# A change to a kernel

A Trainium2 kernel in raw Bass. Each change is traced through the code before it is run; then its result is given, and at the end why.

## The inputs

From the reference program:

~~~python
D_MODEL = 1024
BATCH = 1
SEQ = 128
DEPTH = 2
DEC_BATCH = 1
DEC_SEQ = 256
PAST_LEN = 128
GRID_W = 64
D_CONV = 512
CONV_K = 31
N_HEADS = 8
QK_NOPE = 64
QK_ROPE = 32
QK_DIM = QK_NOPE + QK_ROPE
V_DIM = 64
Q_LORA = 256
KV_LORA = 128
N_GROUPS = 4
EXPERTS_PER_GROUP = 4
N_EXPERTS = N_GROUPS * EXPERTS_PER_GROUP
TOP_K_IN_GROUP = 2
D_EXPERT = 256
ROPE_BASE = 10000.0
Q_BLOCK = 128
EPS = 1e-6
IN_W = 2 * D_CONV + Q_LORA + KV_LORA + QK_ROPE + 2 * D_MODEL
kernel_name = 'hybrid_conv_mla_hmoe_diffusion_step'
~~~

The reference program's inputs, by name, type and shape:

~~~text
x_prompt: float32 [1, 128, 1024]
x_sample: float32 [1, 256, 1024]
cache_ckv: float32 [1, 2, 128, 128]
cache_krope: float32 [1, 2, 128, 32]
c: float32 [1, 1024]
c_ctx: float32 [1024]
w_ada: float32 [2, 1024, 6144]
b_ada: float32 [2, 6144]
norm1: float32 [2, 1024]
w_in: float32 [2, 1024, 3488]
q_lora_norm: float32 [2, 256]
w_uq: float32 [2, 256, 768]
kv_lora_norm: float32 [2, 128]
w_ukv: float32 [2, 128, 1024]
q_norm: float32 [2, 96]
k_norm: float32 [2, 96]
w_o: float32 [2, 512, 1024]
conv_dw: float32 [2, 31, 512]
conv_dw_b: float32 [2, 512]
conv_ln_g: float32 [2, 512]
conv_ln_b: float32 [2, 512]
w_pw2: float32 [2, 512, 1024]
w_out: float32 [2, 1024, 1024]
norm2: float32 [2, 1024]
w_group: float32 [2, 1024, 4]
b_group: float32 [2, 4]
w_expert: float32 [2, 1024, 16]
b_expert: float32 [2, 16]
w1: float32 [2, 16, 1024, 256]
w3: float32 [2, 16, 1024, 256]
w2: float32 [2, 16, 256, 1024]
~~~

## The kernel

This version passes the check below. Parts that the changes do not touch are left out, as marked.

~~~python
from contextlib import ExitStack
import numpy as np
import concourse.bass as bass
from concourse import mybir
F32 = mybir.dt.float32
I32 = mybir.dt.int32
F32R = mybir.dt.float32r
ALU = mybir.AluOpType
ACT = mybir.ActivationFunctionType
AX_X = mybir.AxisListType.X
P = 128
LAYERS = 2
D = 1024
KD = D // P
# ... lines 15 to 22 left out
TAPS = 31
HALF = TAPS // 2
H, NOPE, ROPE, VD = 8, 64, 32, 64
QK = NOPE + ROPE
NF = ROPE // 4
QL, KVL = 256, 128
LAT_W = QL + KVL + ROPE
SMALL = 296
GROUPS, EPG = 4, 4
EXPERTS = GROUPS * EPG
FE = 256
EPS = 1e-6
U_CTX = HALF
U_LAT = HALF + CTX + HALF
U_W = U_LAT + LAT + HALF
Z_W = U_W - 2 * HALF
Z_LAT = CTX + HALF
UNIT = 2048
SLOTS = 6
ADA_UNITS = 6 * D * KD // UNIT
# ... lines 43 to 49 stand in the diff
COND_AT = 32 - 2
# ... lines 51 to 57 stand in the diff
            out += [("first", b), ("first", FIRST_STEPS + b)]
            if b < 2:
                out.append(("lat", b))
        out.append(("glu", 0))
        for c in range(1, KC):
            out += [("glu", c), next(ada)]
        out += [("uq", 0), ("ukv", 0)]
    else:
        out = [next(ada) for _ in range(ADA_AHEAD)] + [("lat", 0), ("lat", 1), next(ada)]
        for c in range(KC):
            out += [("glu", c), next(ada)]
        out += [("uq", 0), ("ukv", 0)]
    for c in range(KD):
        out += [("gate", c)] + [next(ada) for _ in range(GATE_ADAS[l][c])]
    nxt = iter(range(ADA_FIRST))
    for name in ("wo", "pw2"):
        for c in range(2):
            out += [(name, c), ("next", next(nxt))]
# ... lines 76 to 83 stand in the diff
PRE_BASE = [sum(PRE_UNITS[:l]) for l in range(LAYERS + 1)]
PAIR = 2
PAIRS = GROUPS // PAIR
PAIR_EXPERTS = PAIR * EPG
PAIR_UNITS = 3 * PAIR_EXPERTS
SPLIT = [e for e in PRE[0] if e[0] in ("lat", "glu", "gate", "wo", "pw2", "wout")]
SPLIT_AT = {e: n for n, e in enumerate(SPLIT)}
PRE_SPLITS = len(SPLIT)
EARLY_SPLITS = SPLIT_AT[("wo", 0)]
MOE_PLACES = 4
def place_of(n):
    if SPLIT_AT[("gate", 0)] <= n < EARLY_SPLITS:
        return (n - SPLIT_AT[("gate", 0)]) % 2
    return (n - EARLY_SPLITS + 2) % 3 if n >= EARLY_SPLITS else n % 3
def pair_stream():
    out = [("up", 0, 0), ("up", 0, 1)]
    for e in range(PAIR_EXPERTS - 1):
        out += [("up", e + 1, 0), ("up", e + 1, 1), ("down", e, 0)]
    return out + [("down", PAIR_EXPERTS - 1, 0)]
STREAM = pair_stream()
STREAM_AT = {e: n for n, e in enumerate(STREAM)}
_FIELDS = [("b_ada", 48), ("norm1", KD), ("norm2", KD), ("dw", KC * TAPS), ("dw_b", KC), ("ln_g", KC),
# ... lines 106 to 125 left out
def pair_steps(last):
# ... lines 127 to 138 left out
    return [(kind, n) for kind, n in out
            if not last or kind not in ("gather", "weights") and not (kind == "split" and n >= PAIR_UNITS)]
def adas_after(l, kind, c):
    n = PRE_AT[l][(kind, c)] + 1
    out = []
    while n < PRE_UNITS[l] and PRE[l][n][0] in ("ada", "next"):
# ... lines 145 to 175 left out
def pre_jobs():
    jobs = []
    def add(name, index, taker, bank=None):
        if bank is None:
            bank = add.next
            add.next = (add.next + 1) % add.banks
        jobs.append((name, index, bank, taker))
    add.next, add.banks = 1, ADA_BANK
# ... lines 184 to 210 left out
    for kind, n in attention_steps():
        if kind == "scores":
            add("s", n, "act", SCORE_BANKS[n % 3])
        elif kind == "turn":
            add("pT", n, "act" if n % 2 else "dve", TURN_BANKS[n % 3])
        elif kind == "weigh" and n % TT == TT - 1:
            add("oT", n // TT, "dve", 5 + n // TT % 2)
    add.next, add.banks = 0, ADA_BANK
# ... lines 219 to 221 left out
    for c in range(KD):
        add("pw2", c, "dve")
    for c in range(KD):
        if c == KD - 1:
            add("lrow", 0, "act", 2)
        add("wout", c, "dve", c % 2)
        if 2 <= c < HROW_EARLY + 2:
            add("hrow", c - 2, "dve", 5 + c % 2)
    add("ss", 1, "act", 3)
    add("lg", 0, "dve", 4)
    for c in range(HROW_EARLY, KD):
        add("hrow", c, "dve", 5 + c % 2 if c < KD - 1 else 0)
    add("rank", 0, "dve", 3)
    return jobs
JOBS = pre_jobs()
JOB = {(n, i): k for k, (n, i, _, _) in enumerate(JOBS)}
FULL_JOBS = [j for j in JOBS if j[0] != "o"]
FULL = {(n, i): k for k, (n, i, _, _) in enumerate(FULL_JOBS)}
TAKEN = {}
# ... lines 241 to 249 stand in the diff
    with ctx:
        def sem(name):
            return ctx.enter_context(nc.semaphore(name))
        def up32(n):
            return (n + 31) // 32 * 32
        where = [up32(nc.sbuf_base)]
        names = set()
        def place(name, n, dt=F32, at=None):
            assert name not in names
            names.add(name)
            if at is None:
                at = region(n)
            return nc.alloc_sbuf_tensor_at(name, [P, n], dt, offset=at)[:, :]
        def region(n):
            at = where[0]
            where[0] = up32(at + 4 * n)
            return at
        def v3(a, c):
            return a.rearrange("p (c n) -> p c n", c=c)
        ring = place("ring", SLOTS * UNIT)
# ... lines 270 to 274 left out
        ada_rows_at = region(ADA_COLS)
        ada_rows = place("ada_rows", ADA_COLS, at=ada_rows_at)
        places_sum = place("places_sum", PAIR * P, F32R, at=ada_rows_at)
        assert PAIR * P <= ADA_COLS
        mod = v3(place("mod", 48 * 2), 48)
# ... lines 280 to 285 left out
        assert TT * P + TT * 5 <= Z_W
# ... lines 287 to 291 left out
        counts = place("counts", 2 * LAYERS + 1, I32)
        rounds, before = counts[0:1, 0:LAYERS], counts[0:1, LAYERS:2 * LAYERS + 1]
# ... lines 294 to 306 left out
        assert CONV_PARTS * TOK + QUADS * Z_W <= CONV_DIAG * TOK and TAPS * QUAD <= 3 * TOK
        conv_at = region(KC * (U_W + Z_W) + 16)
        hrow_lo = v3(place("hrow_lo", TT * D, F32R, at=conv_at), TT)
        srow = v3(place("srow", 2 * P, F32R, at=conv_at + 4 * TT * D), 2)
        assert TT * D + 2 * P <= KC * (U_W + Z_W) + 16
# ... lines 312 to 320 left out
        o_at = q_at + 4 * UNIT
        assert o_at + 4 * UNIT <= k_at + 4 * KT * H * QK
        places_at = region(4 * UNIT)
        qT = v3(place("qT", H * TOK, at=places_at), H)
        kT = v3(place("kT", H * KEYS, at=places_at + 4 * H * TOK), H)
        w_hi = [place(f"w_hi{n}", UNIT, F32R, at=places_at + 4 * 2 * UNIT * n) for n in range(2)]
        w_lo = [place(f"w_lo{n}", UNIT, F32R, at=places_at + 4 * (2 * n + 1) * UNIT) for n in range(2)]
        w_hi.append(place("w_hi2", UNIT, F32R, at=o_at))
        w_lo.append(place("w_lo2", UNIT, F32R, at=q_at))
        w_hi.append(place("w_hi3", UNIT, F32R, at=v_at))
        w_lo.append(place("w_lo3", UNIT, F32R, at=h_hi_at + 4 * KD * TOK))
        work_at = region(3 * TOK + 2 * TOK + KEYS + 1024)
        hrow_hi = v3(place("hrow_hi", TT * D, F32R, at=work_at), TT)
        shift_flat = place("shift_parts", KD * SHIFT_ROWS, F32R, at=work_at + 4 * TT * D)
# ... lines 335 to 350 left out
        assert 2 * KD * PAIR * P <= KD * TOK + UNIT
        hs = v3(place("hs", 2 * FE, at=gates_at + 4 * (KD * TOK + UNIT)), 2)
        hm = v3(place("hm", 2 * FE, at=gates_at + 4 * (KD * TOK + UNIT + 2 * FE)), 2)
        moe_at = h_hi_at
        y_hi = [place("y_hi0", D, F32R, at=gates_at + 4 * 2 * KD * PAIR * P), place("y_hi1", D, F32R, at=moe_at)]
        y_lo = [place("y_lo0", D, F32R, at=q_at + 4 * 2 * UNIT), place("y_lo1", D, F32R, at=moe_at + 4 * D)]
        assert 2 * KD * PAIR * P + D <= KD * TOK + UNIT and 2 * UNIT + D + FE <= (TT + KT) * H * QK
        hT_hi = place("hT_hi", 2 * FE, F32R, at=moe_at + 4 * 2 * D).rearrange("p (s c n) -> p s c n", s=2, c=2)
        hT_lo = [v3(place("hT_lo0", FE, F32R, at=q_at + 4 * (2 * UNIT + D)), 2),
                 v3(place("hT_lo1", FE, F32R, at=moe_at + 4 * (KD * TOK + UNIT + TT * PAIR * P)), 2)]
        pickT = [place("pickT0", TOK, F32R, at=moe_at + 4 * (2 * D + 2 * FE)),
                 place("pickT1", TOK, F32R, at=work_at + 4 * TT * D)]
        assert 2 * D + 2 * FE + TOK <= KD * TOK and TT * D + TOK <= 3 * TOK + 2 * TOK + KEYS + 1024
        pick = v3(place("pick", TT * PAIR * P, F32R, at=moe_at + 4 * (KD * TOK + UNIT)), TT)
        assert UNIT + TT * PAIR * P + FE <= KD * TOK
        unused = place("unused", TT * LAT_W + ROPE, at=q_at + 4 * 2 * UNIT)
        assert 2 * UNIT + TT * LAT_W + ROPE <= (TT + KT) * H * QK
        assert where[0] <= nc.sbuf_usable_end
# ... lines 369 to 400 left out
        assert at[0] <= SMALL
# ... lines 402 to 412 left out
        assert rt_at[0] <= KT * ROPE
# ... lines 414 to 421 left out
        def pf(name):
            a, b = FIELD[name]
            return par[:, a:b]
        route_w = pf("route_w").rearrange("p (c n) -> p c n", c=KD)
        dw = pf("dw").rearrange("p (c n) -> p c n", c=KC)
        def slot(s, n=1):
            return ring[:, s * UNIT:(s + n) * UNIT]
# ... lines 429 to 431 left out
        par_loaded = sem("par_loaded")
# ... lines 433 to 440 left out
        adaT_full = sem("adaT_full")
        adaT_taken = sem("adaT_taken")
# ... lines 443 to 491 left out
        routed = sem("routed")
# ... lines 493 to 522 left out
        def rounds_before(eng, l):
# ... lines 524 to 526 left out
            return eng.value_load(before[0:1, l:l + 1], min_val=0, max_val=3 * PAIRS * LAYERS)
# ... lines 528 to 562 left out
        def _(sp):
# ... lines 564 to 567 left out
            for l in range(LAYERS):
# ... lines 569 to 603 left out
            total = rounds_before(sp, LAYERS)
# ... lines 605 to 608 left out
            sp.wait_ge(ckv_stored, 32 * LAYERS)
        @block.gpsimd
        def _(pool):
            pool.dma_start(par, par_in[0]).then_inc(par_loaded, 16)
            for l in range(LAYERS):
                pool.wait_ge(sq_ready, l * 2 * KD + KD)
                settle(pool)
                nc.gpsimd.memset(u[:, :, :], 0.0).then_inc(u_cleared, 1)
                pool.wait_ge(par_loaded, l * 16 + 16)
                pool.wait_ge(loaded, 32)
                nc.gpsimd.tensor_tensor(conv_diag, fold.unsqueeze(1).broadcast_to([P, TAPS, QUAD]),
                                        dw[:, 0, :].unsqueeze(2).broadcast_to([P, TAPS, QUAD]), ALU.mult
                                        ).then_inc(taps_spread, 1)
                wait_taken(pool, l, "latT", 2)
                pool.dma_start(ckv_out[l], ckvT[:, 0:CTX]).then_inc(ckv_stored, 16)
                pool.dma_start(kr_out[l], kr[:, 0, :]).then_inc(ckv_stored, 16)
                for i in range(SCORES):
                    n = CTX if score_of(i)[1] == 0 else LAT + PAST
                    pool.wait_ge(sums_inverted, l * SCORES + (i + 1))
                    nc.gpsimd.tensor_scalar(probs[i % PROBS][:, 0:n], probs[i % PROBS][:, 0:n], row_sum[:, i:i + 1], None,
                                            ALU.mult).then_inc(probs_scaled, 1)
                if l < LAYERS - 1:
                    pool.wait_ge(routed, l + 1)
                    pool.dma_start(par, par_in[l + 1]).then_inc(par_loaded, 16)
        @block.tensor
        def _(pe):
            mm = nc.tensor.matmul
            held = []
            def first(ins):
                if held:
                    ins.then_inc(held.pop(0), 1)
                return ins
            def transposes(out, srcs):
                for n, src in enumerate(srcs):
                    m = nc.tensor.transpose(out[:, n * P:(n + 1) * P], src, ident)
                    if n == 0 and len(srcs) > 1:
                        first(m)
                return m
            def product(out, lhs, rhs):
                n = len(lhs)
                for i in range(n):
                    m = mm(out, lhs[i], rhs[i], start=(i == 0), stop=(i == n - 1))
                    if i == 0 and n > 1:
                        first(m)
                return m
            def split_product(out, lhs, rhs, start=True, stop=True, await_chunk=None):
                n = len(lhs)
                for i, ((lh, ll), (rh, rl)) in enumerate(zip(lhs, rhs)):
                    if await_chunk is not None:
                        await_chunk(i)
                    for j, (a, b) in enumerate(((lh, rh), (lh, rl), (ll, rh))):
                        m = mm(out, a, b, start=(start and i == 0 and j == 0), stop=(stop and i == n - 1 and j == 2))
                        if i == 0 and j == 0:
                            first(m)
                return m
            def ada_rows_of(w, u, units):
                w = v3(w, KD)
                at = COND_AT - 2 * u
                for c in range(2):
                    for j in range(4):
                        m = mm(ps[32 * j:32 * j + 32, ADA_BANK, 0:ADA_COLS], condp[:, 2 * j + c, at:at + 32], w[:, 2 * j + c, :],
                               start=(u == 0 and c == 0), stop=(u == units - 1 and c == 1))
                        if c == 0 and j == 0:
                            first(m)
                return m
            def ada_columns(batches):
                pe.wait_ge(ada_taken, batches)
                for c in range(2):
                    m = mm(ps[:, ADA_BANK, c * 32:(c + 1) * 32], ada_rows[:, c * P:(c + 1) * P], fold, start=True, stop=True)
                    if c == 0:
                        first(m)
                m.then_inc(adaT_full, 1)
            pe.wait_ge(loaded, 32)
            pe.wait_ge(condp_ready, 1)
            for l in range(LAYERS):
# ... lines 684 to 694 left out
                def raw_unit(kind, c):
                    at = PRE_AT[l][(kind, c)]
                    pe.wait_ge(w_landed[pre_slot(l, at)], base16 + turns_in(l, at))
                    return slot(pre_slot(l, at))
                def split_unit(kind, c, chunks, width=None):
                    n = SPLIT_AT[(kind, c)]
                    wait_made(pe, base, n)
                    used = chunks * width if width else UNIT
                    hi, lo = (v3(a[place_of(n)][:, 0:used], chunks) for a in (w_hi, w_lo))
                    return lambda a, b: [(hi[:, d, a:b], lo[:, d, a:b]) for d in range(chunks)]
                def pairs(hi, lo, chunks, a, b):
                    return [(hi[:, d, a:b], lo[:, d, a:b]) for d in range(chunks)]
                def first_rows(b, k):
                    if k == 0:
                        pe.wait_ge(adaT_taken, b)
                    m = ada_rows_of(raw_unit("first", k * FIRST_STEPS + b), k, 2)
                    if k == 1:
                        m.then_inc(ada_full, 1)
                    held.append(raw_used)
                def ada(entry):
                    kind, n = entry
                    first_unit, end = ADA_PARTS[kind]
# ... lines 717 to 723 stand in the diff
                    m = ada_rows_of(w, n - first_unit, end - first_unit)
                    if n == end - 1:
                        m.then_inc(ada_full, 1)
                    held.append(raw_used)
                def square_sum():
                    out = begin("ss", 0)
                    for c in range(KD):
                        pe.wait_ge(sq_ready, l * 2 * KD + (c + 1))
                        for j in range(QUADS):
                            m = mm(out[QUAD * j:QUAD * (j + 1), 0:QTOK], ones[:, 0:QUAD],
                                   h[:, c, j * QTOK:(j + 1) * QTOK], start=(c == 0), stop=(c == KD - 1))
                            if c + j == 0:
                                first(m)
                    m.then_inc(psum_full, 1)
                def spread_root():
                    out = begin("spread")
                    pe.wait_ge(root_spread, l + 1)
                    for j in range(QUADS):
                        row = ident[:, QUAD * j:QUAD * j + 1].broadcast_to([P, P])
# ... lines 743 to 760 left out
                if l == 0:
# ... lines 762 to 765 left out
                    ada_columns(1)
                    outs = [begin("lat", t) for t in range(TT)]
                    for b in range(1, FIRST_STEPS):
                        first_rows(b, 0)
                        first_rows(b, 1)
                        ada_columns(b + 1)
# ... lines 772 to 775 left out
                else:
                    square_sum()
                    ada(PRE[l][0])
                    spread_root()
                    for e in PRE[l][1:ADA_AHEAD]:
                        ada(e)
                    outs = [begin("lat", t) for t in range(TT)]
                    for c in range(KD):
                        latent(c, outs)
                        if c == LAT_ADA:
                            for e in adas_after(l, "lat", 1):
                                ada(e)
                tokens = pairs(h_hi, h_lo, KD, 0, TOK)
                for c in range(KC):
# ... lines 790 to 794 left out
                    for e in adas_after(l, "glu", c):
                        ada(e)
# ... lines 797 to 832 left out
                for c in range(KD):
# ... lines 834 to 838 left out
                    for e in adas_after(l, "gate", c):
                        ada(e)
# ... lines 841 to 844 left out
                for n, (name, tiles) in enumerate((("qT", TT), ("kT", KT))):
# ... lines 846 to 850 left out
                    if n == 0:
# ... lines 852 to 855 left out
                        ada_columns(batches_before(l, "ada") + 1)
# ... lines 857 to 862 left out
                def turn_probs(i):
                    hd, t = score_of(i)
                    out = begin("pT", i)
                    if TURN_BANKS[i % 3] == ADA_BANK and i < 3:
                        pe.wait_ge(adaT_taken, batches_before(l, "ada") + 1)
# ... lines 868 to 892 left out
                for kind, n in attention_steps():
                    {"scores": scores, "turn": turn_probs, "weigh": weigh, "wo": wo_ahead}[kind](n)
# ... lines 895 to 902 left out
                for e in adas_after(l, "wo", 0):
                    ada(e)
                def widen(name, n, rhs, await_first=None):
                    w = split_unit(name, n, len(rhs))
                    for c in range(4):
                        out = begin(name, n * 4 + c)
                        if c == 0 and await_first is not None:
# ... lines 910 to 912 left out
                    for e in adas_after(l, name, n):
                        ada(e)
# ... lines 915 to 931 left out
                def behind_wout(c):
# ... lines 933 to 938 left out
                    if c == 6:
# ... lines 940 to 942 left out
                        if l < LAYERS - 1:
                            ada_columns(batches_before(l, "next") + 1)
# ... lines 945 to 950 left out
                    out = begin("lg")
                    wait_taken(pe, l, "lrow")
                    for t in range(TT):
                        mm(out[:, t * NR:(t + 1) * NR], lrow[:, t * P:(t + 1) * P], fold[:, 0:NR],
                           start=(t == 0), stop=False)
                    for st in range(2):
                        n = (TT + st) * NR
                        mm(out[:, n:n + NR], lrow[:, TOK + st:TOK + st + 1].broadcast_to([P, P]), fold[:, 0:NR],
                           start=False, stop=False)
                tokens = pairs(h_hi, h_lo, KD, 0, TOK)
                for c in range(KD):
                    n, half = divmod(c, 2)
                    if half == 0:
                        w = split_unit("wout", n, KD)
                    out = begin("wout", c)
                    split_product(out[:, 0:TOK], w(half * P, (half + 1) * P), tokens,
                                  await_chunk={0: sum_merged, KD - 1: last_row}.get(c)).then_inc(psum_full, 1)
                    if half == 1:
                        held.append(split_used)
# ... lines 970 to 975 stand in the diff
                for t in range(TT):
                    first(mm(out[:, t:t + 1], rs[:, t * P:(t + 1) * P], ones[:, 0:1], start=(t == 0), stop=False))
                pe.wait_ge(sq_ready, l * 2 * KD + 2 * KD)
                for t in range(TT):
                    m = mm(out[:, t:t + 1], h[:, KD - 1, t * P:(t + 1) * P], ones[:, 0:1], start=False, stop=(t == TT - 1))
                m.then_inc(psum_full, 1)
                out = ps_of("lg")
                pe.wait_ge(xa_ready, l * KD + KD)
                for t in range(TT):
                    m = mm(out[:, t * NR:(t + 1) * NR], xa[:, KD - 1, t * P:(t + 1) * P], route_w[:, KD - 1, :],
                           start=False, stop=(t == TT - 1))
# ... lines 987 to 992 stand in the diff
                for t in range(TT):
                    n = TT - t
# ... lines 995 to 1007 stand in the diff
                    for b in range(PAIR):
                        m = product(ps[:, 7, FE + b * n:FE + (b + 1) * n], [pick[:, t, b * P:(b + 1) * P].bitcast(F32) for t in range(TT)],
                                    [cwr[:, t, :] for t in range(TT)])
                    m.then_inc(cwg_full, 1)
                def place_sums(i):
                    pe.wait_ge(pick_ready, i * PAIR + (l + 1) * PAIR)
                    for t in range(TT):
                        m = mm(ps[:, 3, 0:PAIR * P], rms_rows[:, t, :], pick[:, t, :], start=(t == 0), stop=(t == TT - 1))
                        if t == 0:
                            first(m)
                    m.then_inc(ind_full, 1)
                def gather(i, quarter):
                    if quarter >= 2:
                        pe.wait_ge(hg_dve, i * QUARTERS + (quarter - 1))
                    for c in range(2):
                        out = ps[:, 4 + quarter % 2, c * PAIR * P:(c + 1) * PAIR * P]
                        f = 2 * quarter + c
                        for t in range(TT):
                            for part, src in enumerate((hrow_hi, hrow_lo)):
# ... lines 1027 to 1035 left out
                def pair_round(i, leads, last):
                    mbase = pe.snap(splits_before(pe, l, i) + PRE_SPLITS)
                    nxt = pe.snap(i + 1)
# ... lines 1039 to 1081 left out
                    def back(c, b):
# ... lines 1083 to 1085 left out
                        first(mm(out, y_hi[b][:, c * P:(c + 1) * P], pickT[b], start=(b == 0), stop=False))
# ... lines 1087 to 1094 left out
                    for e in range(PAIR_EXPERTS):
# ... lines 1096 to 1104 left out
                        elif not last:
                            pe.wait_ge(pickT_taken, i * PAIR + PAIR)
                            place_sums(nxt)
                            gather(nxt, 0)
                            gather(nxt, 1)
                        down(e)
                    if not last:
                        gather(nxt, 2)
                        gather(nxt, 3)
                        gather_weights(nxt)
# ... lines 1115 to 1119 left out
                    for c in range(BACK_EARLY, KD):
                        bank = BACK_BANKS[c]
                        if not last and bank in (7, 4, 5):
                            if bank == 7:
                                pe.wait_ge(cwg_taken, nxt + 1)
                            else:
                                pe.wait_ge(hg_dve, nxt * QUARTERS + (bank - 1))
# ... lines 1127 to 1130 left out
                    assert not held
# ... lines 1132 to 1140 left out
        def _(act):
# ... lines 1142 to 1154 left out
            for l in range(LAYERS):
# ... lines 1156 to 1162 left out
                def norm():
# ... lines 1164 to 1170 left out
                    af(rs[:, 0:QTOK], ps_of("ss", 0)[:, 0:QTOK], ACT.Sqrt, bias=eps[:, 0:1],
                       scale=1.0 / D).then_inc(taken["act"], 1)
                    hi(1 if l > 0 else 0)
                    for c in range(KD):
                        if l > 0 and c == 0 or l == 0 and c % 2 == 0:
                            act.wait_ge(layer_set, c // 2 + 1 if l == 0 else FIRST_STEPS + l)
                        act.wait_ge(xn_ready, l * KD + (c + 1))
                        for st, (a, b) in enumerate(((0, CTX), (CTX, TOK))):
                            m = af(h_hi[:, c, a:b], h[:, c, a:b], ACT.Identity, bias=mod[:, c, st:st + 1], scale=1.0)
# ... lines 1180 to 1190 left out
                chain(af(unused[:, TT * LAT_W:TT * LAT_W + ROPE], pf("cache_kr"), ACT.Square, accum_out=kr_ss[:, TT:TT + 1]))
# ... lines 1192 to 1228 left out
                af(z[:, 0, :], ps_of("csum")[:, 0:Z_W], ACT.Identity, bias=pf("dw_b")[:, 0:1]).then_inc(taken["act"], 1)
# ... lines 1230 to 1279 left out
                for c in range(KC):
                    m = af(z[:, c, :], z[:, c, :], ACT.Silu, scale=pf("ln_g")[:, c:c + 1], bias=pf("ln_b")[:, c:c + 1])
# ... lines 1282 to 1313 left out
                af(rms, ps_of("ss", 1)[:, 0:TT], ACT.Sqrt, bias=eps[:, 0:1], scale=1.0 / D).then_inc(taken["act"], 1)
# ... lines 1315 to 1335 left out
                def pair_round(i, last):
                    hi = make_hi_of(i)
                    nxt = act.snap(i + 1)
# ... lines 1339 to 1359 left out
                    for kind, n in pair_steps(last):
                        if kind == "gather":
                            if n == 0:
                                sums_placed(nxt)
                            gathered(nxt, n)
                        elif kind != "weights":
                            {"split": hi, "places": places, "gate": silu, "turn": hT, "sum": total}[kind](n)
# ... lines 1367 to 1382 left out
        def _(dve):
# ... lines 1384 to 1408 left out
            def ada_copy(batches):
                dve.wait_ge(ada_full, batches)
                copy(ada_rows, ps[:, ADA_BANK, 0:ADA_COLS]).then_inc(ada_taken, 1)
            def ada_finish(batches, out, bias, units):
                dve.wait_ge(adaT_full, batches)
                src = ps[:, ADA_BANK, 0:64].rearrange("p (c u s) -> p c u s", c=2, s=2)[:, :, 0:units, :]
                vt(out.rearrange("p (u c) s -> p c u s", c=2), src,
                   bias.rearrange("p (u c) -> p c u", c=2).unsqueeze(3).broadcast_to([P, 2, units, 2]), ALU.add
                   ).then_inc(adaT_taken, 1)
            def first_finish(b):
                dve.wait_ge(adaT_full, b + 1)
                src = ps[:, ADA_BANK, 0:64].rearrange("p (c u s) -> p c u s", c=2, s=2)[:, :, 0:2, :]
                out = mod[:, 0:2 * ADA_FIRST, :].rearrange("p (k b c) s -> p b c k s", k=2, c=2)[:, b]
                bias = const[:, C_ADA:C_ADA + 2 * ADA_FIRST].rearrange("p (k b c) -> p b c k", k=2, c=2)[:, b]
                vt(out, src, bias.unsqueeze(3).broadcast_to([P, 2, 2, 2]), ALU.add).then_inc(adaT_taken, 1)
            dve.sem_inc(split_lo, 1)
            dve.sem_inc(x_moe, KD)
            for l in range(LAYERS):
# ... lines 1427 to 1436 left out
                def gain(which, name, a=0, b=KD):
                    return stt(amp[:, which, a:b, :], mod[:, 24 * which + 8 + a:24 * which + 8 + b, :], 1.0,
                               pf(name)[:, a:b].unsqueeze(2).broadcast_to([P, b - a, 2]), ALU.add, ALU.mult)
                def first_gain(b):
                    ada_copy(b + 1)
                    first_finish(b)
                    dve.wait_ge(adaT_taken, b + 1)
# ... lines 1444 to 1457 left out
                else:
                    dve.wait_ge(adaT_taken, batches_before(l, "ada"))
# ... lines 1460 to 1483 left out
                if l > 0:
                    dve.wait_ge(layer_set, FIRST_STEPS + l)
                def below(c):
                    dve.wait_ge(h_hi_done, l * KD + (c + 1))
                    for st, (a, b) in enumerate(((0, CTX), (CTX, TOK))):
                        m = stt(h_lo[:, c, a:b], h[:, c, a:b], mod[:, c, st:st + 1],
# ... lines 1490 to 1504 left out
                mark(copy(kr[:, TT, :], pf("cache_kr")))
# ... lines 1506 to 1509 left out
                def conv_taps(chunks, n):
                    for _ in range(n):
# ... lines 1512 to 1516 left out
                        if tap == 0:
                            wait_taken(dve, l, "glu_a", c)
                            m = vs(z[:, c, :], src, dw[:, c, 0:1], pf("dw_b")[:, c:c + 1], ALU.mult, ALU.add)
# ... lines 1520 to 1528 left out
                for c in range(KC):
# ... lines 1530 to 1535 left out
                    if c == LATT_AFTER:
                        mark(copy(ckvT[:, TOK:KEYS], pf("cache_ckv")))
                        for n in range(3):
                            wait_full(dve, l, "latT", n)
                            part = pf("q_lora")[:, n:n + 1] if n < 2 else pf("kv_lora")
# ... lines 1541 to 1583 left out
                def gain_queries():
                    dve.wait_ge(dve_order, count[0])
                    for t in range(TT):
                        mark(vt(q[:, t, :, :], q[:, t, :, :], bc_row(pf("q_norm"), H), ALU.mult))
# ... lines 1588 to 1597 left out
                def gain_keys():
                    dve.wait_ge(dve_order, count[0])
                    for t in range(KT):
                        mark(vt(k[:, t, :, :], k[:, t, :, :], bc_row(pf("k_norm"), H), ALU.mult))
                steps = [None, divide_queries, gain_queries, lambda: rotate_rows(q), divide_keys, gain_keys,
                         lambda: rotate_rows(k), None]
                for c in range(KD):
                    if steps[c] is not None:
                        steps[c]()
                    conv_taps(KC, CONV_GATES[c])
                    if 8 + c < EARLY_SPLITS:
                        lo(8 + c)
                ada_copy(batches_before(l, "ada") + 1)
                assert sum(taps_done) == KC * TAPS
                wait_full(dve, l, "mean")
                for c in range(KC):
                    m = stt(z[:, c, :], ps_of("mean")[:, 0:Z_W], -1.0 / DC, z[:, c, :], ALU.mult, ALU.add)
                m.then_inc(taken["dve"], 1)
                wait_taken(dve, l, "var")
                chain(nc.vector.reciprocal(rs[:, :], rs[:, :]))
                wait_taken(dve, l, "mean")
# ... lines 1619 to 1626 stand in the diff
                    n = CTX if score_of(i)[1] == 0 else LAT + PAST
                    wait_full(dve, l, "s", i)
                    nc.vector.tensor_reduce(row_max[:, i:i + 1], ps_of("s", i)[:, 0:n], AX_X, ALU.max, negate=True
                                            ).then_inc(max_ready, 1)
                def copy_pT(i):
                    n = CTX if score_of(i)[1] == 0 else LAT + PAST
                    wait_full(dve, l, "pT", i)
                    if i >= TURNED:
                        wait_weighed(dve, l, (i - TURNED) // 2)
                    copy(probsT[:, i % TURNED, 0:n], ps_of("pT", i)[:, 0:n]).then_inc(taken["dve"], 1)
                def invert(i):
                    wait_taken(dve, l, "s", i)
                    nc.vector.reciprocal(row_sum[:, i:i + 1], row_sum[:, i:i + 1]).then_inc(sums_inverted, 1)
                def oT_rest(p):
                    dve.wait_ge(oT_hi_done, l * 4 + (p + 1))
                    lower(oT_lo[:, p, :], ps_of("oT", p)[:, 0:TOK], oT_hi[:, p, :]).then_inc(taken["dve"], 1)
                def lo_half(half):
                    n = EARLY_SPLITS
                    a, b = half * (UNIT // 2), (half + 1) * (UNIT // 2)
# ... lines 1646 to 1670 left out
                shift2 = mod[:, 3 * KD:4 * KD, :]
# ... lines 1672 to 1676 left out
                splits = iter(range(EARLY_SPLITS + 3, PRE_SPLITS))
                for c in range(KD):
# ... lines 1679 to 1681 left out
                    if c % 4 == 3:
                        lo(next(splits))
# ... lines 1684 to 1686 left out
                for c in range(KD):
# ... lines 1688 to 1693 left out
                    if c % 4 == 3:
                        if c == KD - 1:
                            finish_sum(c)
                        lo(next(splits))
# ... lines 1698 to 1703 left out
                for c in range(KD):
                    if l < LAYERS - 1 and c == KD - 2:
                        ada_copy(batches_before(l, "next") + 1)
                    if l < LAYERS - 1 and c == KD - 1:
                        ada_finish(batches_before(l, "next") + 1, mod[:, 0:2 * ADA_FIRST, :],
                                   pf("b_ada")[:, 2 * (ADA_UNITS - ADA_FIRST):2 * ADA_UNITS], ADA_FIRST)
# ... lines 1710 to 1714 left out
                    for st, (a, b) in enumerate(((0, CTX), (CTX, TOK))):
                        m = stt(x[:, c, a:b], ps_of("wout", c)[:, a:b], mod[:, 16 + c, st:st + 1], x[:, c, a:b],
# ... lines 1717 to 1748 left out
                chain(vt(lshift, src[:, TT:TT + 2, :], pf("route_b").unsqueeze(1).broadcast_to([P, 2, NR]), ALU.add))
                for t in range(TT):
                    m = stt(lg[:, t, :], src[:, t, :], inv[:, t:t + 1], lshift[:, min(t, 1), :], ALU.mult, ALU.add)
                m.then_inc(taken["dve"], 1)
                wait_taken(dve, l, "lg")
                g_lg = lg[:, :, 0:GROUPS]
                chain(nc.vector.tensor_reduce(best, g_lg, AX_X, ALU.max))
                one_hot(oh_r[:, 0:TT, :], g_lg, best).then_inc(onehot_ready, 1)
                for c in range(HROW_EARLY, KD):
                    rows_rest(c)
                dve.wait_ge(onehot_ready, l + 1)
                wait_full(dve, l, "rank")
                rank = ps_of("rank")[:, 0:(TT + 1) * 4].rearrange("p (t n) -> p t n", n=4)
                mark(vt(tie, rank[:, 0:TT, :], oh_g, ALU.mult))
                nc.vector.tensor_reduce(most[:, 0:1], rank[:, TT, :], AX_X, ALU.max).then_inc(taken["dve"], 1)
                dve.wait_ge(dve_order, count[0])
                mark(nc.vector.tensor_reduce(pos, tie, AX_X, ALU.add))
                wait_taken(dve, l, "rank")
                chain(vs(most[:, 1:2], most[:, 0:1], float(P), 1.0, ALU.is_gt, ALU.add))
                chain(stt(most[:, 2:3], most[:, 0:1], float(2 * P), most[:, 1:2], ALU.is_gt, ALU.add))
# ... lines 1769 to 1783 stand in the diff
                    for t in range(TT):
                        own = tmp16[:, t * 16:(t + 1) * 16].rearrange("p (e g) -> p e g", e=EPG)
                        mark(vt(own, lg[:, t, GROUPS:NR].rearrange("p (g e) -> p e g", g=GROUPS),
                                oh_g[:, t, :].unsqueeze(1).broadcast_to([P, EPG, GROUPS]), ALU.mult))
                    dve.wait_ge(dve_order, count[0])
                    chain(nc.vector.tensor_reduce(e_own.rearrange("p t e -> p (t e)"),
                                                  tmp16.rearrange("p (n g) -> p n g", g=GROUPS), AX_X, ALU.add))
                    chain(nc.vector.tensor_reduce(m1, e_own, AX_X, ALU.max))
                    chain(one_hot(oh_1, e_own, m1))
                    chain(stt(e_rest, oh_1, -3.0e38, e_own, ALU.mult, ALU.add))
                    chain(nc.vector.tensor_reduce(m2, e_rest, AX_X, ALU.max))
                    vt(ex[:, :, 4], m2, m1, ALU.subtract).then_inc(ex_in, PAIRS)
                def weigh_experts(i0):
                    chain(one_hot(oh_2, e_rest, m2))
                    dve.wait_ge(ex_out, dve.snap(i0 + PAIRS))
                    mark(nc.vector.tensor_reduce(gw, exo[:, :, 0:4], AX_X, ALU.add))
                    chain(vs(dn, exo[:, :, 4], 1.0, None, ALU.add))
                    chain(vt(dn, dn, gw, ALU.mult))
                    chain(nc.vector.reciprocal(v1, dn))
# ... lines 1803 to 1820 left out
                def pair_round(i, pair, last):
                    lo = make_lo_of(i)
                    nxt = dve.snap(i + 1)
# ... lines 1824 to 1836 left out
                    def places(_):
# ... lines 1838 to 1840 left out
                        make_pick(0 if last else (pair + 1) * PAIR)
# ... lines 1842 to 1848 left out
                    for kind, n in pair_steps(last):
                        if kind == "gather":
                            gathered(nxt, n)
                        elif kind == "weights":
                            weighed(nxt)
                        else:
                            {"split": lo, "places": places, "gate": gated, "turn": hT, "sum": total}[kind](n)
                    for c, bank in enumerate(BACK_BANKS):
                        dve.wait_ge(back_full, i * KD + (c + 1))
                        for st, (a, b) in enumerate(((0, CTX), (CTX, TOK))):
                            m = stt(x[:, c, a:b], ps[:, bank, a:b], mod[:, 40 + c, st:st + 1], x[:, c, a:b],
# ... lines 1860 to 1872 left out
                    weigh_experts(i0)
                    lo(2)
                    weighed(i0)
                    for pair in range(PAIRS):
                        pair_round(dve.snap(i0 + pair) if pair else i0, pair, pair == PAIRS - 1)
def _fold(w, cols):
    kk, n = w.shape
    return w.reshape(kk // P, P, n // cols, cols).transpose(2, 1, 0, 3).reshape(n // cols, P, kk // P * cols)
def _unit(a):
    out = np.zeros((P, UNIT), np.float32)
    out[:, :a.shape[1]] = a
    return out[None]
def _pre_units(w, l):
    w_in = w["w_in"][l]
    i0, i3 = 2 * DC, 2 * DC + LAT_W
    glu = w_in[:, :i0].reshape(D, 2, KC, P).transpose(0, 2, 1, 3).reshape(D, i0)
    latent = _fold(w_in[:, i0:i3], LAT_W).reshape(P, 2, 4 * LAT_W)
    ukv = w["w_ukv"][l].reshape(KVL, H, NOPE + VD)
    ukv = np.concatenate([ukv[:, :, :NOPE].reshape(KVL, -1), ukv[:, :, NOPE:].reshape(KVL, -1)], axis=1)
# ... lines 1892 to 1898 stand in the diff
    up = w13.reshape(EXPERTS, 2, 4, P, 2 * FE).transpose(0, 1, 3, 2, 4).reshape(EXPERTS, 2, P, UNIT)
    down = w["w2"][l].reshape(EXPERTS, 2, P, D).transpose(0, 2, 1, 3).reshape(EXPERTS, P, UNIT)
    return np.stack([np.stack([up[pair * PAIR_EXPERTS + e, half] if kind == "up" else down[pair * PAIR_EXPERTS + e]
                               for kind, e, half in STREAM]) for pair in range(PAIRS)])
def _columns(a):
    return a.reshape(-1, P).T
def _params(w, l):
    row = lambda a: np.broadcast_to(a.reshape(1, -1), (P, a.size))
    route = np.concatenate([w["w_group"][l], w["w_expert"][l]], axis=1)
    parts = {
        "b_ada": np.concatenate([_columns(w["b_ada"][l])[:, 16:], _columns(w["b_ada"][(l + 1) % LAYERS])[:, :16]], axis=1),
        "norm1": _columns(w["norm1"][l]), "norm2": _columns(w["norm2"][l]),
        "dw": w["conv_dw"][l].reshape(TAPS, KC, P).transpose(2, 1, 0).reshape(P, -1),
        "dw_b": _columns(w["conv_dw_b"][l]), "ln_g": _columns(w["conv_ln_g"][l]), "ln_b": _columns(w["conv_ln_b"][l]),
        "q_lora": _columns(w["q_lora_norm"][l]), "kv_lora": _columns(w["kv_lora_norm"][l]),
        "q_norm": row(w["q_norm"][l]), "k_norm": row(w["k_norm"][l]),
        "route_b": row(np.concatenate([w["b_group"][l], w["b_expert"][l]])),
        "route_w": route.reshape(KD, P, NR).transpose(1, 0, 2).reshape(P, -1),
        "cache_ckv": w["cache_ckv"][0, l].T, "cache_kr": w["cache_krope"][0, l],
# ... lines 1918 to 1933 left out
def kernel(**inputs):
# ... lines 1935 to 1938 left out
    arrays = {
        "wpre": np.concatenate([_pre_units(w, l) for l in range(LAYERS)]),
        "wmoe": np.stack([_moe_units(w, l) for l in range(LAYERS)]),
        "x0": np.ascontiguousarray(tokens.reshape(TOK, KD, P).transpose(2, 1, 0)),
        "cond": np.ascontiguousarray(np.stack([_columns(w["c_ctx"]), _columns(w["c"][0])], axis=2)),
        "par_in": np.stack([_params(w, l) for l in range(LAYERS)]),
        "const_in": np.concatenate([_constants(), _columns(w["b_ada"][0])[:, :16]], axis=1),
    }
    nc = bacc.Bacc("TRN2", target_bir_lowering=False, num_devices=1)
    args = [nc.dram_tensor(n, a.shape, F32, kind="ExternalInput").ap() for n, a in arrays.items()]
    outs = [("x_out", (P, KD, TOK)), ("ckv_out", (LAYERS, P, CTX)), ("kr_out", (LAYERS, CTX, ROPE))]
    args += [nc.dram_tensor(n, s, F32, kind="ExternalOutput").ap() for n, s in outs]
    build(nc, *args)
    r = run_bass_kernel_spmd(nc, [arrays], core_ids=[0]).results[0]
    y = r["x_out"].transpose(2, 1, 0).reshape(TOK, D)
    return (y[None, :CTX], y[None, CTX:], r["ckv_out"].transpose(0, 2, 1)[None], r["kr_out"][None])
~~~

## The check

Each version is built for the chip and then run in the instruction-level simulator with its race detector on. The run must end, and the outputs must be finite and agree with the reference within bounds. A version can fail by a data race, a semaphore race, a deadlock, NaN or inf, wrong values, a read of memory that it has not written, or a refusal by the build. The simulator fills memory that was never written with NaN and refuses most reads of bytes that still belong to an earlier tile.

## Change 1, to the kernel above

~~~diff
--- before.py
+++ after.py
@@ -43,7 +43,8 @@
 ADA_FIRST = 2 * D * KD // UNIT
 ADA_COLS = UNIT // KD
 FIRST_STEPS = ADA_FIRST // 2
-GATE_ADAS = [(1, 2, 2, 2, 2, 2, 1, 1), (1,) * KD]
+GATE_ADAS = [(1, 1, 1, 1, 1, 1, 1, 2), (0, 1, 0, 1, 0, 1, 0, 1)]
+ADA_LATE = 5 * D * KD // UNIT
 ADA_AHEAD = 3
 ADA_BANK = 7
 QTOK = TOK // 4
@@ -51,7 +52,7 @@
 LAT_ADA = 3
 NEXT_WOUT = (1, 1, 2, 0)
 def pre_stream(l):
-    ada = iter([("ada", n) for n in range(ADA_FIRST, ADA_UNITS)])
+    ada = iter([("ada", n) for n in range(ADA_FIRST, ADA_LATE)])
     if l == 0:
         out = []
         for b in range(FIRST_STEPS):
@@ -76,8 +77,8 @@
     for c in range(4):
         out.append(("wout", c))
         out += [("next", next(nxt)) for _ in range(NEXT_WOUT[c])]
-    assert not list(nxt)
-    return out
+    assert not list(nxt) and not list(ada)
+    return out + [("late", n) for n in range(ADA_LATE, ADA_UNITS)]
 PRE = [[e for e in pre_stream(l) if l < LAYERS - 1 or e[0] != "next"] for l in range(LAYERS)]
 PRE_AT = [{e: n for n, e in enumerate(units)} for units in PRE]
 PRE_UNITS = [len(units) for units in PRE]
@@ -241,9 +242,9 @@
 for _who in ("act", "dve"):
     for _k, (_n, _i, _, _) in enumerate([j for j in JOBS if j[3] == _who]):
         TAKEN[(_n, _i)] = (_who, _k)
-ADA_PARTS = {"ada": (ADA_FIRST, ADA_UNITS), "next": (0, ADA_FIRST)}
+ADA_PARTS = {"ada": (ADA_FIRST, ADA_LATE), "late": (ADA_LATE, ADA_UNITS), "next": (0, ADA_FIRST)}
 def batches_before(l, kind):
-    return FIRST_STEPS + 2 * l + (0 if kind == "ada" else 1)
+    return FIRST_STEPS + 3 * l + {"ada": 0, "next": 1, "late": 2 if l < LAYERS - 1 else 1}[kind]
 N_TAKEN = {who: sum(j[3] == who for j in JOBS) for who in ("act", "dve")}
 def build(nc, wpre, wmoe, x0, cond, par_in, const_in, x_out, ckv_out, kr_out):
     ctx = ExitStack()
@@ -717,7 +718,7 @@
                     w = raw_unit(kind, n)
                     if n == first_unit:
                         pe.wait_ge(adaT_taken, batches_before(l, kind))
-                        if kind == "next":
+                        if kind != "ada":
                             wait_taken(pe, l, "pT", max(i for i in range(SCORES) if TURN_BANKS[i % 3] == ADA_BANK))
                         else:
                             pe.wait_ge(x_moe, done * KD + (BACK_BANKS.index(ADA_BANK) + 1))
@@ -970,6 +971,8 @@
                         for e in adas_after(l, "wout", n):
                             ada(e)
                     behind_wout(c)
+                rest = [("late", n) for n in range(ADA_LATE, ADA_UNITS)]
+                ada(rest[0])
                 fold_rows()
                 out = begin("ss", 1)
                 pe.wait_ge(sums_ready, l + 1)
@@ -987,6 +990,7 @@
                 m.then_inc(psum_full, 1)
                 for c in range(HROW_EARLY, KD):
                     turn_rows(c)
+                ada(rest[1])
                 out = begin("rank")
                 pe.wait_ge(onehot_ready, l + 1)
                 mm(out[:, 0:(TT + 1) * GROUPS], counting[:, P:2 * P], oh_r, start=True, stop=False)
@@ -995,13 +999,15 @@
                     m = mm(out[:, (t + 1) * GROUPS:(TT + 1) * GROUPS], counting[:, 0:P],
                            oh_r[:, t:t + 1, :].broadcast_to([P, n, GROUPS]), start=False, stop=(t == TT - 1))
                 m.then_inc(psum_full, 1)
+                for e in rest[2:]:
+                    ada(e)
+                ada_columns(batches_before(l, "late") + 1)
                 assert not held
                 pe.wait_ge(routed, l + 1)
                 n = passes(pe, l)
                 wait_taken(pe, l, "rank")
                 wait_taken(pe, l, "srow")
-                if l < LAYERS - 1:
-                    pe.wait_ge(adaT_taken, batches_before(l, "next") + 1)
+                pe.wait_ge(adaT_taken, batches_before(l, "late") + 1)
                 settle(pe)
                 def gather_weights(i):
                     n = EPG + 1
@@ -1619,8 +1625,8 @@
                 for c in range(KC):
                     m = vt(z[:, c, :], z[:, c, :], rs[:, :], ALU.mult)
                 m.then_inc(z_normed, 1)
-                ada_finish(batches_before(l, "ada") + 1, mod[:, 2 * ADA_FIRST:2 * ADA_UNITS, :],
-                           pf("b_ada")[:, 0:2 * (ADA_UNITS - ADA_FIRST)], ADA_UNITS - ADA_FIRST)
+                ada_finish(batches_before(l, "ada") + 1, mod[:, 2 * ADA_FIRST:2 * ADA_LATE, :],
+                           pf("b_ada")[:, 0:2 * (ADA_LATE - ADA_FIRST)], ADA_LATE - ADA_FIRST)
                 dve.wait_ge(adaT_taken, batches_before(l, "ada") + 1)
                 gain(1, "norm2").then_inc(gain2_ready, 1)
                 def peak(i):
@@ -1769,15 +1775,19 @@
                 mark(copy(rounds[0:1, l:l + 1], most[0:1, 2:3]))
                 chain(stt(low[0:1, 0:1], most[0:1, 2:3], float(PAIRS), prev[0:1, :], ALU.mult, ALU.add))
                 copy(before[0:1, l + 1:l + 2], low[0:1, 0:1]).then_inc(routed, 1)
-                def make_pick(g):
+                def make_pick(g, between=None):
                     for b in range(PAIR):
+                        if b == 1 and between is not None:
+                            between()
                         for t in range(TT):
                             m = vs(pick[:, t, b * P:(b + 1) * P], slot_no, pos[:, t:t + 1], oh_g[:, t, g + b:g + b + 1],
                                    ALU.is_equal, ALU.mult)
                         m.then_inc(pick_ready, 1)
-                make_pick(0)
+                make_pick(0, lambda: ada_copy(batches_before(l, "late") + 1))
                 dve.wait_ge(routed, l + 1)
                 n = passes(dve, l)
+                ada_finish(batches_before(l, "late") + 1, mod[:, 2 * ADA_LATE:2 * ADA_UNITS, :],
+                           pf("b_ada")[:, 2 * (ADA_LATE - ADA_FIRST):2 * (ADA_UNITS - ADA_FIRST)], ADA_UNITS - ADA_LATE)
                 rewind()
                 def choose(i0):
                     mark(vt(ex[:, :, 0:4], g_lg, b4(best), ALU.subtract))
@@ -1892,7 +1902,8 @@
     by = {"lat": np.concatenate([_unit(latent[:, n]) for n in range(2)]), "glu": _fold(glu, 256),
           "gate": _fold(w_in[:, i3:], 256), "uq": _unit(_fold(w["w_uq"][l], H * QK)[0]), "ukv": _unit(ukv),
           "pw2": _fold(w["w_pw2"][l], 512), "wo": _fold(w["w_o"][l], 512), "wout": _fold(w["w_out"][l], 256),
-          "ada": _fold(w["w_ada"][l], ADA_COLS), "first": _fold(w["w_ada"][l], ADA_COLS), "next": _fold(w["w_ada"][(l + 1) % LAYERS], ADA_COLS)}
+          "ada": _fold(w["w_ada"][l], ADA_COLS), "first": _fold(w["w_ada"][l], ADA_COLS),
+          "late": _fold(w["w_ada"][l], ADA_COLS), "next": _fold(w["w_ada"][(l + 1) % LAYERS], ADA_COLS)}
     return np.stack([by[kind][n] for kind, n in PRE[l]])
 def _moe_units(w, l):
     w13 = np.concatenate([w["w1"][l], w["w3"][l]], axis=2)
~~~

### Trace

1. The diff, hunk by hunk.
 - Constants: `GATE_ADAS` shrinks, `ADA_LATE = 5*1024*8//2048 = 20`.
 - `pre_stream`: "ada" now covers units 8..19, and four ("late", 20..23) units are appended after the last wout.
 - `ADA_PARTS`, `batches_before`: counts for `ada_full`, `ada_taken`, `adaT_full`, `adaT_taken`.
 - PE `ada`: "late" takes the pT wait before writing PSUM bank 7.
 - PE tail: late units around the `ss`, `lg`, `hrow`, `rank` jobs; `ada_columns`; then an `adaT_taken` wait.
 - DVE: first `ada_finish` writes mod 16..39; `make_pick` gets an `ada_copy` between b=0 and b=1; a second `ada_finish` writes mod 40..47 from `b_ada` columns 24..31.
 - Host: the "late" weights.

2. Does the stream balance? Layer 0 takes 3 adas with glu and 1+1+1+1+1+1+1+2 = 9 with the gates, 12 in all. Layer 1 takes 3+1+4 = 8, then 4 with the gates, also 12. Units 8..19 are 12, so `assert not list(nxt) and not list(ada)` holds; "next" takes 4 + (1+1+2+0) = 8. The unit totals per layer do not change (12+4 = 16).

3. Could `adas_after(l, "wout", 3)` issue late units twice? Its loop stops at a kind outside `("ada", "next")`, so "late" is issued only by the explicit calls. `raw_unit("late", n)` finds its slot through `PRE_AT`, and the host stacks the same order. The loader's per-kind release code is left out.

4. Batch numbers. Layer 0: first 0..3, ada 4, next 5, late 6. Layer 1: ada 7, late 8. `FIRST_STEPS + 3*l + ...` gives 4, 5, 6, then 7 and 8. The first late unit of layer 0 waits `adaT_taken` >= 6, met once next is finished at DVE's c=7. Its `ada_copy` waits `ada_full` >= 7, `ada_columns` waits `ada_taken` >= 7, and `ada_finish` waits `adaT_full` >= 7. These agree.

5. `held`: `ada(rest[0])` appends `raw_used`, and a `first(...)` in the ss job can pop it. `ada(rest[1])` appends one; the rank matmuls do not call `first`. `rest[2]` pops it, `rest[3]` pops the next, and the c=0 matmul of `ada_columns` pops the last. `assert not held` is met if the list is down to at most one entry before `rest[2]`, which the six calls' pops give.

6. Bank 7: does another group open there meanwhile? The tail jobs use banks 0, 1, 2, 3, 4, 5 and 6. `gather_weights` writes bank 7 only after `pe.wait_ge(adaT_taken, batches_before(l, "late") + 1)`. The `start` flag at u=0 clears each quadrant of bank 7 only. The Trainium skill's PSUM page limits the clear to that bank and the written quadrants, so interleaving with other banks is harmless.

7. `ada_rows` shares bytes with `places_sum`. DVE writes it in the late `ada_copy`, PE reads it in `ada_columns`, and `adaT_taken` >= 7 follows both. `place_sums` comes after that wait, and ACT's write of `places_sum` should follow `ind_full` (its line is left out). Ordered on the PE side.

8. Deadlock? DVE increments `routed`, runs b=0 of `make_pick`, then waits `ada_full`. PE reaches rest[2] and rest[3] after rank, which needs `onehot_ready`, incremented earlier. PE's `ada_columns` waits `ada_taken` from that copy, and only afterwards waits `routed`. Late 23 sits six units behind a "next" unit that PE has already consumed, so its slot does not depend on the blocked DVE. `pick_ready` is delayed but PE waits on it only later. No cycle in the printed lines.

9. Shapes of the late finish: mod[:, 40:48] viewed "(u c)" with c=2 gives u=4, src takes units 0:4, and the bias slice 24:32 has 8 columns. Host `b_ada` starts at column 16, so 24 is column 40. The values are right if `par` still holds this layer. Mod 40..47 is read in the printed lines only as `mod[:, 40 + c, st:st + 1]`, after the finish on DVE. shift2 (24..31) and scale2 (32..39) are covered by the earlier batch.

10. Who may overwrite the bias bytes? `pf("b_ada")` is `par[:, a:b]`, one tensor for both layers. The pool queue, printed whole, ends each layer with:
 `pool.wait_ge(routed, l + 1)`
 `pool.dma_start(par, par_in[l + 1]).then_inc(par_loaded, 16)`
 This is guarded by `if l < LAYERS - 1`, so it runs at l=0. The question is whether every DVE read of `par` precedes the `routed` increment.

11. Before the change the last `b_ada` read printed in layer 0 was the "next" `ada_finish` at DVE's c=7 of the wout loop, before `copy(before[...]).then_inc(routed, 1)`. The new `ada_finish(batches_before(l, "late") + 1, ..., pf("b_ada")[:, 24:32] ...)` stands after it: `routed` reaches 1, then `make_pick`, `dve.wait_ge(routed, l + 1)`, `passes`, and only then the finish. Its own wait is `adaT_full` >= 7, from PE.

12. Could another edge hold the DMA back? The pool's earlier waits in layer 0 (`sums_inverted`, conv, latT) were met long before, and none involves `adaT_taken` or `adaT_full`. The only gate is `routed` >= 1, which precedes the finish on DVE. In the other direction, the finish has no `par_loaded` wait, and neither has the PE chain from late units to `adaT_full`. So the DMA write of all of `par` and the DVE read of `b_ada` columns 24..31 are unordered on every schedule of layer 0.

13. What would it read? The Trainium skill's DMA page gives about 2 µs fixed cost, with order given only by the completion semaphore. The read may get layer 0's bias or layer 1's; the missing edge is itself what a race detector reports. In layer 1 the pool issues no further load, so only layer 0 is exposed.

14. Weighing: stream counts, batch numbers, bank 7, `ada_rows`, `held` and the wait graph close. The `par` overwrite released by `routed` does not: the new bias read was moved behind the signal that declares `par` free. That is certain in layer 0 and comes before any output comparison. The forecast is a data race on `par` between the gpsimd DMA and the DVE late finish.

Verdict before the run: it fails with a data race (chance of passing: 4 in 100).

### Result

The version failed with a data race.

~~~text
RaceCondition: Single-core race (core 0)
READ(par_51) without proper synchronization with prior op WRITE(par_51) that updates par_loaded to 32, but this READ only waited on par_loaded >= 16. The prior op is SDMA packets on SWDGE queue 0 (qPoolDynamic) engines 0,1,2,3,4,5,6,7,8,9,10,11,12,13,14,15 (#3 on engine 0).
Prior Instruction I-1216 :  PL DMACopy wait:S[routed]>=1 out=[dt.float32@par_51_set:[[735, 128], [1, 735]]] in=[dt.float32@par_in_set+94080:[[735, 128], [1, 735]]] queue=qPoolDynamic mode=Copy oob_is_err=True cce_op=AluOpType.bypass single_packet=False ant_dge_precooked=False  update:S[par_loaded]+=16
Current Instruction I-10464 : DVE TensorTensor wait:S[adaT_full]>=7 out=[dt.float32@mod_57_set+80:[[96, 128], [2, 2], [4, 4], [1, 2]]] in=[dt.float32@ps_set+3584:[[4096, 128], [32, 2], [1, 8]], dt.float32@par_51_set+24:[[735, 128], [1, 2], [2, 4], [0, 2]]] op=AluOpType.add  update:S[adaT_taken]++1
~~~

## Trying a fix

Steps 10 to 12 found it: I-1216 reloads `par` on `routed` >= 1 while I-10464, the late `ada_finish` on `adaT_full` >= 7, still reads `b_ada`. The reload must also await that read's own increment, `adaT_taken` >= 7; `routed` still covers the earlier reads.

~~~diff
--- before.py
+++ after.py
@@ -631,4 +631,5 @@
                 if l < LAYERS - 1:
                     pool.wait_ge(routed, l + 1)
+                    pool.wait_ge(adaT_taken, batches_before(l, "late") + 1)
                     pool.dma_start(par, par_in[l + 1]).then_inc(par_loaded, 16)
         @block.tensor
~~~

The seventh `adaT_taken` increment is the late finish itself, so the reload follows the bias read. Batch 8 belongs to layer 1 and comes after the seventh on DVE, so the new wait counts no stray increment. The late chain in layer 0 awaits nothing from the reload, so no cycle appears. The remaining risk is a second fault in layer 1 or in left-out slot code that the race concealed. Chance of passing: 86 in 100.

The patched version passed the check.

The run confirms that the added wait closes the reported race and brings no deadlock or second fault in the simulator; the patched version was not run on a chip. It cures the fault: the reload is issued only after the bias read has completed. It keeps the whole change and gives up only the reload's overlap with the steps from `routed` to the late finish.

## Why change 1 failed

The message gives the unordered pair, with the reload's write as the prior op. By the code the read wants layer 0's bias, so the reload must be ordered after every read of the old contents. Before the change, the finish for these `mod` columns preceded `routed` on DVE, so that signal covered the read. By the code, a chip had no such edge after the change either, so layer 1's bias could enter layer 0's `mod[:, 40:48]`. Wrong values on a chip: not run.

The trace in hindsight. Steps 10 to 12 decided it.

One step is too broad: step 8, "Late 23 sits six units behind a "next" unit that PE has already consumed". That holds for layer 0, where the tail is next, next, wout 3, late 20 to 23. Layer 1 has no "next" units, and six back from late 23 is wout 1.

Step 5's "six calls' pops" rests on left-out lines, as do step 8's slot map and ACT's write of `places_sum` in step 7. The patched version's pass settles the doubts on deadlock, `held`, bank 7 and `ada_rows` for the simulator only.

To carry over. When a read of a reloaded buffer is moved later, find the signals that let the reload start and check that the read still comes before one of them. Here the late `b_ada` read moved behind `routed`, which until the patch freed `par` alone.
